# A change to a kernel

A Trainium2 kernel in Tile for eight cores. Each change is traced through the code before it is run; then its result is given, and at the end why.

## The inputs

From the reference program:

~~~python
D_MODEL = 1024
BATCH = 1
SEQ = 2048
DEPTH = 1
CHUNK = 64
Q_BLOCK = 128
EPS = 1e-6
MASK_VALUE = -1e30
MIN_FORGET = 1e-6
D_MIX = D_MODEL
S5_WIDTH = D_MIX // 4
DIFF_WIDTH = 3 * D_MIX // 8
HGRN_WIDTH = D_MIX - S5_WIDTH - DIFF_WIDTH
S5_GROUP = 16
S5_GROUPS = S5_WIDTH // S5_GROUP
S5_STATE = 64
S5_DT_MIN = 1e-3
S5_DT_MAX = 1e-1
DIFF_HEADS = 6
DIFF_VDIM = DIFF_WIDTH // DIFF_HEADS
DIFF_QKDIM = DIFF_VDIM // 2
HGRN_HEADS = 6
HGRN_DIM = HGRN_WIDTH // HGRN_HEADS
D_FF = 2816
CONV_WIDTH = 3
IN_SIZES = (S5_WIDTH,
            DIFF_WIDTH, DIFF_WIDTH, DIFF_WIDTH,
            HGRN_WIDTH, HGRN_WIDTH, HGRN_WIDTH, HGRN_WIDTH)
D_IN = sum(IN_SIZES)
kernel_name = "hybrid_s5_diffattn_hgrn2_convffn"
_first_inputs = setup_float32
_narrow_inputs = setup_float32
~~~

The reference program's inputs, by name, type and shape, before any split over the cores:

~~~text
x: bfloat16 [1, 2048, 1024]
norm_mix_g: bfloat16 [1, 1024]
w_in: bfloat16 [1, 1024, 2944]
s5_lambda_re: bfloat16 [1, 16, 64]
s5_lambda_im: bfloat16 [1, 16, 64]
s5_log_step: bfloat16 [1, 16]
s5_b_re: bfloat16 [1, 16, 64, 16]
s5_b_im: bfloat16 [1, 16, 64, 16]
s5_c_re: bfloat16 [1, 16, 16, 64]
s5_c_im: bfloat16 [1, 16, 16, 64]
s5_d: bfloat16 [1, 256]
s5_w_glu: bfloat16 [1, 256, 256]
diff_lambda_q1: bfloat16 [1, 32]
diff_lambda_k1: bfloat16 [1, 32]
diff_lambda_q2: bfloat16 [1, 32]
diff_lambda_k2: bfloat16 [1, 32]
diff_subln_g: bfloat16 [1, 64]
hgrn_lb_logits: bfloat16 [1, 384]
hgrn_norm_g: bfloat16 [1, 64]
w_out: bfloat16 [1, 1024, 1024]
norm_ffn_g: bfloat16 [1, 1024]
w_up: bfloat16 [1, 1024, 2816]
w_gate: bfloat16 [1, 1024, 2816]
conv_w: bfloat16 [1, 3, 2816]
conv_b: bfloat16 [1, 2816]
w_down: bfloat16 [1, 2816, 1024]
final_norm_g: bfloat16 [1024]
~~~

## The kernel

This version passes the check below. Parts that the changes do not touch are left out, as marked.

~~~python
import math
import ml_dtypes
import numpy as np
from concourse import mybir
import concourse.bass as bass
BF = mybir.dt.bfloat16
F32 = mybir.dt.float32
I32 = mybir.dt.int32
U16 = mybir.dt.uint16
ACT = mybir.ActivationFunctionType
ALU = mybir.AluOpType
AX = mybir.AxisListType
NC = 8
D = 1024
EPS = 1e-6
H = 6
C_U, C_Q, C_K, C_V = 0, 256, 640, 1024
C_HQ, C_HF, C_HI, C_HG = 1408, 1792, 2176, 2560
KW = H * 256
VW = H * 65
VX = 2 * VW + H
NT = 22
SLOPES = [2.0 ** (-8.0 * (i + 1) / H) for i in range(H)]
LEVELS = [64, 32, 16, 8]
def bf16(v):
    import struct
    u = struct.unpack("<I", struct.pack("<f", v))[0]
    u = (u + 0x7FFF + ((u >> 16) & 1)) & 0xFFFF0000
    return struct.unpack("<f", struct.pack("<I", u))[0]
M29 = 2.0 ** 29
TBW = 2060 - 768 + 64
ZO = TBW
KMC = 2 * VW
def core_tables():
# ... lines 35 to 39 left out
    for c in range(NC):
# ... lines 41 to 43 left out
        R = np.maximum(j[None, :] - i[:, None], 0).astype(np.float64)
# ... lines 45 to 96 left out
def input_shard_spec():
    ax = ("core_a", "core_b", "hbm")
    return {
        "s5_lambda_re": (None, ax, None),
        "s5_lambda_im": (None, ax, None),
        "s5_log_step": (None, ax),
        "s5_b_re": (None, ax, None, None),
        "s5_b_im": (None, ax, None, None),
        "s5_c_re": (None, ax, None, None),
        "s5_c_im": (None, ax, None, None),
    }
def kernel(tc, ins, outs):
    nc = tc.nc
    V, A, G, T, S = nc.vector, nc.scalar, nc.gpsimd, nc.tensor, nc.sync
# ... lines 111 to 117 left out
    with es:
# ... lines 119 to 124 left out
        def p1(name, shape, dt=F32):
            return ps1.tile(shape, dt, name=name, tag="p1")
        def p2(name, shape, dt=F32):
            return ps2.tile(shape, dt, name=name, tag="p2")
        def p3(name, shape, dt=F32):
            return ps3.tile(shape, dt, name=name, tag="p3")
        pa = p1
# ... lines 132 to 138 left out
        KN = 69
        A.preload_act_table_set("natural_log_exp_and_others")
        xc = mid.tile([128, 2, D], BF, name="xc")
# ... lines 142 to 150 left out
        hgt = pin.enter_context(tc.sbuf_pool(name="hgt", bufs=1, side="right"))
        xs = wip.tile([128, 2, D], BF, name="xs", tag="xs")
        tbf = cst.tile([128, TBW], BF, name="tbf")
        tf32 = cst.tile([128, 16], F32, name="tf32")
        rows1 = cst.tile([8, 128], BF, name="rows1")
        rows1d = cst.tile([2, 128], BF, name="rows1d")
        rows2 = cst.tile([96, 128], BF, name="rows2")
        def wtile(src, pool=None, after=None):
            t = (pool or wst).tile([128, 8, 256], BF, name="w", tag="w")
            if after is not None:
                G.tensor_copy(t[:, 0, 0:2], after)
            S.dma_start(out=t[:], in_=src)
            return t
        wi = {}
        def load_wi(j):
            n = min(256, 2944 - 256 * j)
            t = wst.tile([128, 8, 256], BF, name="w", tag="w")
            S.dma_start(out=t[:, :, 0:n], in_=w_in[0, :, 256 * j:256 * j + n].rearrange("(k p) f -> p k f", p=128))
            wi[j] = t
# ... lines 170 to 172 left out
        A.dma_start(out=rows1[0:8, :], in_=ins["norm_mix_g"][0, :].rearrange("(a b) -> a b", b=128))
# ... lines 174 to 176 left out
        A.dma_start(out=xs[:], in_=xv[bass.ds(pid, 1), :, :].rearrange("o (g p) d -> p (o g) d", p=128))
        for j in (1, 7, 8, 6, 10, 11, 9, 0):
            load_wi(j)
        sK = wip.tile([128, KW], BF, name="sK")
        sV = wip.tile([128, VX], BF, name="sV")
        kK = kvp.tile([128, NC, KW], BF, name="kK")
        kV = kvp.tile([128, NC, VX], BF, name="kV")
# ... lines 184 to 189 left out
        ident = tbf[:, 0:128]
# ... lines 191 to 197 left out
        Mk = cst.tile([128, H, 128], BF, name="Mk")
# ... lines 199 to 201 left out
        kvv = wip.tile([128, KN], F32, name="kvv")
        G.iota(kvv[:, 0:5], [[1, 5]], base=0, channel_multiplier=0, allow_small_or_imprecise_dtypes=True)
        G.iota(kvv[:, 5:69], [[4, 64]], base=4, channel_multiplier=0, allow_small_or_imprecise_dtypes=True)
        ABx = wip.tile([128, 2, 4, 32], BF, name="ABx")
        CAx = wip.tile([128, 2, 8, 32], BF, name="CAx")
        G.memset(ABx[:], 0.0)
        G.memset(CAx[:], 0.0)
        s5p = wip.tile([128, 3], BF, name="s5p")
# ... lines 210 to 213 left out
        braw = wip.tile([128, 2, 16], BF, name="braw")
        craw = wip.tile([32, 2, 64], BF, name="craw")
# ... lines 216 to 218 left out
        lamv = cst.tile([128, 4, 32], BF, name="lamv")
        sublng = cst.tile([128, 64], BF, name="sublng")
        hnorm = cst.tile([128, 64], BF, name="hnorm")
        wglu = cst.tile([128, 2, 256], BF, name="wglu")
        pc1 = cst.tile([128, 10], F32, name="pc1")
        pc2 = cst.tile([128, 96], F32, name="pc2")
# ... lines 225 to 229 left out
        mhalf = cst.tile([128, 16], F32, name="mhalf")
        V.memset(mhalf[:], -0.5)
        def rms_scale(dst, ss, n, width):
            V.tensor_scalar(ss, ss, 1.0 / width, EPS, op0=ALU.mult, op1=ALU.add)
            G.tensor_tensor(dst, ss, mhalf[:, 0:n], op=ALU.pow)
        epsc = cst.tile([128, 1], F32, name="epsc")
        V.memset(epsc[:], EPS)
        def rms_act(dst, ss, width):
            A.activation(ss, ss, ACT.Ln, scale=1.0 / width, bias=epsc[:])
            A.activation(dst, ss, ACT.Exp, scale=-0.5)
        def norm_transpose(xt, gcol, dst, pool):
            ss = sm.tile([128, 2], F32, name="ss")
            rr = sm.tile([128, 2], F32, name="rr")
# ... lines 243 to 246 left out
            xnt = pool.tile([128, 2, D], BF, name="xnt", tag="xnt", bufs=1)
# ... lines 248 to 253 left out
        hT = wip.tile([128, 8, 256], BF, name="hT")
        hsT = wip.tile([128, 8, 256], BF, name="hsT", tag="hsT")
        norm_transpose(xc, gmix, lambda g: hT[:, :, g * 128:(g + 1) * 128], wip)
        def proj_fm(col, src, n=256):
            j, o = col // 256, col % 256
            p = p1("pf", [128, 256])
            for k in range(8):
                T.matmul(p[:], lhsT=wi[j][:, k, o:o + 128], rhs=src[:, k, :], start=(k == 0), stop=(k == 7))
            return p
        def proj_tm(col, g, src, n=384):
            p = p1("ptm", [128, n])
            c0 = col
            while c0 < col + n:
                j, o = c0 // 256, c0 % 256
                m = min(256 - o, col + n - c0)
                for k in range(8):
                    T.matmul(p[:, c0 - col:c0 - col + m], lhsT=src[:, k, g * 128:(g + 1) * 128], rhs=wi[j][:, k, o:o + m],
                             start=(k == 0), stop=(k == 7))
                c0 += m
            return p
# ... lines 274 to 276 left out
        Qa = kvp.tile([128, H, 256], BF, name="Qa")
# ... lines 278 to 290 left out
        sq = hgt.tile([128, KW], BF, name="sqk", tag="dl", bufs=2)
        A.activation(sq[:], sK[:], ACT.Square)
        kn = sm.tile([128, H], F32, name="kn")
        pk1 = p2("pk1", [128, 1024])
        pk2 = p2("pk2", [128, 512])
        for n in range(3):
            T.matmul(pk1[:, n * 512:(n + 1) * 512] if n < 2 else pk2[:], lhsT=E1, rhs=sq[:, n * 512:(n + 1) * 512], start=True, stop=True)
        V.tensor_reduce(kn[:, 0:4], pk1[:].rearrange("p (h t) -> p h t", t=256), axis=AX.X, op=ALU.max)
        V.tensor_reduce(kn[:, 4:6], pk2[:].rearrange("p (h t) -> p h t", t=256), axis=AX.X, op=ALU.max)
# ... lines 300 to 313 left out
        G.dma_start(out=hnorm[:], in_=ins["hgrn_norm_g"][0, :].partition_broadcast(128))
        norm_transpose(xs, gmix, lambda g: hsT[:, :, g * 128:(g + 1) * 128], wip)
        scale = 32.0 ** -0.5
        for i in range(3):
            p = proj_fm(C_Q + 128 * i, hsT)
            for r in range(4):
                h, c = (4 * i + r) // 2, r % 2
                if r < 2:
                    V.tensor_scalar(Qa[64 * c:64 * c + 32, h, :], p[32 * r:32 * r + 32, :], scale, None, op0=ALU.mult)
                else:
                    A.mul(Qa[64 * c:64 * c + 32, h, :], p[32 * r:32 * r + 32, :], scale)
        s5f = wip.tile([128, 3], F32, name="s5f")
        V.tensor_copy(s5f[:], s5p[:])
        lre, lim = s5f[:, 0:1], s5f[:, 1:2]
        SBW, SFW = 640, 131
        s5s = hgp.tile([128, SBW], BF, name="s5s")
        s5t = hgp.tile([128, SFW], F32, name="s5t")
        s5sa = hgp.tile([128, NC, SBW], BF, name="s5sa")
        s5ta = hgp.tile([128, NC, SFW], F32, name="s5ta")
        def w1(name, shape, dt=F32):
            return wip.tile(shape, dt, name=name)
        def tt(o, a, b, op):
            V.tensor_tensor(o, a, b, op=op)
# ... lines 337 to 342 left out
        def wrap(t, n, nm):
            ti_ = w1("wi" + nm, [128, n], I32)
            tf_ = w1("wf" + nm, [128, n])
            V.tensor_copy(ti_[:], t)
            V.tensor_copy(tf_[:], ti_[:])
            tt(t, t, tf_[:], ALU.subtract)
            V.tensor_scalar(tf_[:], t, 0.5, None, op0=ALU.is_gt)
            tt(t, t, tf_[:], ALU.subtract)
            V.tensor_scalar(tf_[:], t, -0.5, None, op0=ALU.is_lt)
            tt(t, t, tf_[:], ALU.add)
# ... lines 353 to 366 left out
        sq = hgt.tile([128, KW], BF, name="sqq", tag="dl", bufs=2)
        qn = wip.tile([128, KW], BF, name="qn", tag="xnt")
        A.activation(sq[:], Qa[:].rearrange("p h t -> p (h t)"), ACT.Square)
        tiny = cst.tile([128, 1], F32, name="tiny")
        V.memset(tiny[:], 1e-30)
        pk1 = p2("pk1", [128, 1024])
        pk2 = p2("pk2", [128, 512])
        for n in range(3):
            T.matmul(pk1[:, n * 512:(n + 1) * 512] if n < 2 else pk2[:], lhsT=Eq, rhs=sq[:, n * 512:(n + 1) * 512], start=True, stop=True)
        for n in range(3):
            qnf = hgt.tile([128, 512], F32, name="qnf", tag="dl", bufs=2)
            A.activation(qnf[:], pk1[:, n * 512:(n + 1) * 512] if n < 2 else pk2[:], ACT.Ln, bias=tiny[:])
            A.activation(qn[:, n * 512:(n + 1) * 512], qnf[:], ACT.Exp, scale=0.5)
        pw = w1("pw", [128, 2, 6])
# ... lines 381 to 399 left out
        def cmul(ore, oim, are, aim, bre, bim, t):
            V.tensor_tensor(ore, are, bre, op=ALU.mult)
            V.tensor_tensor(t, aim, bim, op=ALU.mult)
            V.tensor_tensor(ore, ore, t, op=ALU.subtract)
            V.tensor_tensor(oim, are, bim, op=ALU.mult)
            V.tensor_tensor(t, aim, bre, op=ALU.mult)
            V.tensor_tensor(oim, oim, t, op=ALU.add)
# ... lines 407 to 409 left out
        Cc = w1("Cc", [128, 2, 16])
        p = p2("ct", [64, 2, 32], BF)
        for i in range(2):
            T.transpose(p[:, i], craw[:, i], ident[0:32, 0:32])
        V.tensor_copy(Cc[0:64], p[:, :, 0:16])
        V.tensor_copy(Cc[64:128], p[:, :, 16:32])
        AB = w1("AB", [128, 2, 4, 16])
        CA = w1("CA", [128, 2, 5, 16])
# ... lines 418 to 422 left out
        for e in range(2):
            pp = slice(64 * e, 64 * e + 64)
            cc_ = slice(16 * e, 16 * e + 16)
            V.tensor_copy(ABx[pp, :, :, cc_], AB[pp])
            V.tensor_copy(CAx[pp, 0, 3:8, cc_], CA[pp, 0])
            V.tensor_scalar(CAx[pp, 1, 3:8, cc_], CA[pp, 1], -1.0, None, op0=ALU.mult)
        V.tensor_copy(s5s[:, 384:640].rearrange("p (i r c) -> p i r c", i=2, r=4), CAx[:, :, 4:8, :])
        p = p2("wbt", [128, 2, 128], BF)
        for i in range(2):
            T.transpose(p[:, i], ABx[:, i].rearrange("p k c -> p (k c)"), ident)
        V.tensor_copy(s5s[:, 0:256], p[:].rearrange("p i n -> p (i n)"))
        p = p2("tpt", [128, 128])
        for k in range(4):
            for i in range(2):
# ... lines 437 to 444 left out
        def maxpass(h, Rm, Qbd, Z):
            mx = sm.tile([128, 4], F32, name="mx")
            Cht = wip.tile([128, 1024], F32, name="Ch", tag="xs")
            Ch = Cht[:, 0:512]
            G.tensor_scalar(Ch, Rm[:, 0:512], -2.0 * SLOPES[h], None, op0=ALU.mult)
            mp = sm.tile([128, 4, 2], F32, name="mp")
            for u in (3, 2, 1, 0):
                for b0 in range(0, u + 1, 2):
                    nbk = min(2, u + 1 - b0)
                    p = p2("sm", [128, 1024])
                    for bi in range(nbk):
                        r = b0 + bi
                        T.matmul(p[:, bi * 512:(bi + 1) * 512].rearrange("p (r t) -> p r t", r=2), lhsT=Qbd[:, h % 3, u],
                                 rhs=kK[:, 2 * r:2 * r + 2, h * 256:(h + 1) * 256], start=True, stop=True)
                    npl = nbk - 1 if b0 + nbk == u + 1 else nbk
                    if npl > 0:
                        V.tensor_reduce(mp[:, u, 0:1] if b0 == 0 else mp[:, u, 1:2], p[:, 0:512 * npl], axis=AX.X, op=ALU.max)
                    if u == 3 and b0 == 2:
                        V.tensor_tensor(mp[:, u, 0:1], mp[:, u, 0:1], mp[:, u, 1:2], op=ALU.max)
                    if npl < nbk:
                        V.tensor_tensor_reduce(p[:, 512 * npl:512 * nbk], p[:, 512 * npl:512 * nbk], Ch, 1.0,
                                               -3e38 if u == 0 else mp[:, u, 0:1], op0=ALU.add, op1=ALU.max,
                                               accum_out=mx[:, u:u + 1])
            V.tensor_scalar(mx[:], mx[:], -1.0, None, op0=ALU.mult)
            V.tensor_copy(Z[:, h, :, 4], mx[:])
            V.tensor_tensor(Z[:, h, :, 5], mx[:], Z[:, h, :, 4], op=ALU.subtract)
            p = p2("ra", [128, 2, 512])
            for c in range(2):
                for u in range(4):
                    T.matmul(p[64 * c + 32:64 * c + 64, c, u * 64:(u + 1) * 64], lhsT=Z[64 * c:64 * c + 64, h, u],
                             rhs=ident[64 * c:64 * c + 64, 64 * c:64 * c + 64], start=True, stop=True)
            for c in range(2):
                b = 64 * c + 32
                V.tensor_copy(Qa[b:b + 32, h, :], p[b:b + 32, c, 0:256])
        kmx = sm.tile([128, H], F32, name="kmx")
        V.tensor_reduce(kmx[:], kV[:, :, KMC:KMC + H].rearrange("p r h -> p h r"), axis=AX.X, op=ALU.max)
        V.tensor_scalar(kmx[:], kmx[:], 0.25, None, op0=ALU.mult)
        half = cst.tile([128, H], F32, name="half")
        V.memset(half[:], 0.5)
        G.tensor_tensor(kmx[:], kmx[:], half[:], op=ALU.pow)
        pk = wip.tile([128, H, 256], BF, name="pk", tag="hsT")
# ... lines 486 to 488 left out
        uq = wip.tile([128, H, 256], BF, name="uq", tag="xs")
# ... lines 490 to 492 left out
        Qaf = Qa[:].rearrange("p h t -> p (h t)")
        pk1 = p2("pk1", [128, 1024])
        pk2 = p2("pk2", [128, 512])
        gp = sm.tile([128, 4], F32, name="gp")
        for n in range(3):
            o_ = pk1[:, n * 512:(n + 1) * 512] if n < 2 else pk2[:]
            T.matmul(o_, lhsT=Es, rhs=pkf[:, n * 512:(n + 1) * 512], start=True, stop=False)
            T.matmul(o_, lhsT=Ia, rhs=Qaf[:, n * 512:(n + 1) * 512], start=False, stop=True)
        for o_, a, b in ((pk1[:], 0, 1024), (pk2[:], 1024, 1536)):
            for c in range(2):
                q32 = slice(64 * c + 32, 64 * c + 64)
                V.scalar_tensor_tensor(Qaf[q32, a:b], uqf[q32, a:b], -1.0, o_[q32, :], op0=ALU.mult, op1=ALU.add)
            V.tensor_tensor_reduce(o_, uqf[:, a:b], o_, 1.0, 0.0, op0=ALU.add, op1=ALU.max,
                                   accum_out=gp[:, a // 1024:a // 1024 + 1])
        V.tensor_tensor(gp[:, 2:3], gp[:, 0:1], gp[:, 1:2], op=ALU.max)
        fl = sm.tile([128, 1], BF, name="fl")
        V.tensor_scalar(fl[:], gp[:, 2:3], 66.0, None, op0=ALU.is_gt)
        onec = cst.tile([128, 1], BF, name="onec")
        V.memset(onec[:], 1.0)
        pfl = p2("pfl", [1, 1])
        T.matmul(pfl[:], lhsT=fl[:], rhs=onec[:], start=True, stop=True)
        fli = sm.tile([1, 1], I32, name="fli")
        V.tensor_copy(fli[:], pfl[:])
        def kblk(c, h, j):
            return kK[64 * c:64 * c + 64, j // 2, h * 256 + (j % 2) * 128:h * 256 + (j % 2) * 128 + 128]
        def vblk(h, j):
            o = (j % 2) * VW + h * 65
            return kV[:, j // 2, o:o + 65]
        PDs = [atp.tile([128, 2, 2, 8, 128], BF, name="PD%d" % i, bufs=1) for i in range(2)]
        for t in PDs:
# ... lines 523 to 525 left out
        with tc.If(unsafe > 0):
            if True:
                Rm = wip.tile([128, 1024], F32, name="Rm", tag="hsT")
                S.dma_start(out=Rm[:, 0:512], in_=rmd[bass.ds(pid, 1), :, :].rearrange("o p f -> p (o f)"))
                Zt = atp.tile([128, 768], BF, name="Zt", tag="PF")[:]
                S.dma_start(out=Zt, in_=bfd[:, ZO:ZO + 768])
                Z = Zt.rearrange("p (h u m) -> p h u m", h=H, u=4)
                Qb = [(atp, wip)[i].tile([128, 3, 4, 128], BF, name="Qb%d" % i, tag=("PF", "xnt")[i]) for i in range(2)]
# ... lines 534 to 543 left out
        ff = hgt.tile([128, 3, 256], F32, name="ff", tag="dl", bufs=2)
        kk = wip.tile([128, 3, 256], BF, name="kk", tag="sV")
        qq = wip.tile([128, 3, 256], BF, name="qq", tag="sK")
        vv = hgp.tile([128, 2, 384], BF, name="vv")
        sg = hgp.tile([128, 2, 384], BF, name="sg")
# ... lines 549 to 553 left out
        lf = hgt.tile([128, 3, 256], F32, name="lf", tag="dl", bufs=2)
        A.activation(lf[:], ff[:], ACT.Ln, bias=1.0)
        fo = hgt.tile([128, 768], BF, name="fo", tag="el", bufs=2)
        A.activation(fo[:], lf[:].rearrange("p i t -> p (i t)"), ACT.Exp, scale=-1.0)
        G.tensor_tensor(kk[:].rearrange("p i t -> p (i t)"), ff[:].rearrange("p i t -> p (i t)"), fo[:], op=ALU.mult)
        bb = hgt.tile([128, 3, 256], F32, name="bb")
        ones = cst.tile([128, 1], F32, name="ones")
# ... lines 561 to 569 left out
        for src in (qq, sg):
            sf_ = src[:].rearrange("p a b -> p (a b)")
            e1 = hgt.tile([128, 768], BF, name="e1", tag="el", bufs=2)
            e2 = hgt.tile([128, 768], F32, name="e2", tag="dl", bufs=2)
            e3 = hgt.tile([128, 768], BF, name="e3", tag="el", bufs=2)
# ... lines 575 to 580 left out
        for g in range(2):
            p = proj_tm(C_HI, g, hT)
            V.tensor_copy(vv[:, g], p[:])
        uT = hgp.tile([128, 2, 256], BF, name="uT")
        for i in range(2):
            p = proj_fm(C_U + 128 * i, hT)
            V.tensor_copy(uT[:, i], p[:])
        STW = 3 * 64 + 3 + 16
        st = hgp.tile([128, STW], F32, name="st")
        sta = hgp.tile([128, NC, STW], F32, name="sta")
# ... lines 591 to 594 left out
        m20 = cst.tile([128, 1], F32, name="m20")
        V.memset(m20[:], -29.0 * math.log(2.0))
        SM = hgp.tile([128, 2, 3, 2, 128], BF, name="SM")
        SB = hgp.tile([128, 2, 3, 128], BF, name="SB")
        def scores(lh, rh, li):
            for e in range(2):
                hp = slice(64 * e, 64 * e + 64)
                for i0, ni in ((0, 2), (2, 1)):
                    p = p1("hs", [128, 4, 128])
                    for i in range(i0, i0 + ni):
                        for g in range(2):
                            ts_ = slice(g * 128, (g + 1) * 128)
                            T.matmul(p[:, (i - i0) * 2 + g], lhsT=lh[hp, i, ts_], rhs=rh[hp, i, ts_], start=True, stop=True)
                    o_ = SM[:, e, i0:i0 + ni].rearrange("p i g t -> p (i g) t")
                    m_ = hm[:, li].unsqueeze(1).to_broadcast([128, 2 * ni, 128])
                    if li == 4:
                        V.tensor_tensor(o_, p[:, 0:2 * ni], m_, op=ALU.mult)
                    elif li <= 1:
                        hf = LEVELS[li]
                        for q0 in range(0, 128, 2 * hf):
                            A.copy(o_[q0:q0 + hf, :, q0 + hf:q0 + 2 * hf], p[q0:q0 + hf, 0:2 * ni, q0 + hf:q0 + 2 * hf])
                    else:
                        V.copy_predicated(o_, m_.bitcast(U16), p[:, 0:2 * ni])
        dl = hgt.tile([128, 768], F32, name="dl", tag="dl", bufs=2)
        bv = bbf.rearrange("p (n b) -> p n b", b=8)
        G.tensor_tensor(dl[:].rearrange("p (n b) -> p n b", b=8), bv, bv[:, :, 3:4].to_broadcast([128, 96, 8]), op=ALU.subtract)
        XD = hgt.tile([128, 3, 256], BF, name="XD", tag="X", bufs=2)
        XQ = hgt.tile([128, 3, 256], BF, name="XQ", tag="X", bufs=2)
        el = hgt.tile([128, 768], BF, name="el", tag="el", bufs=2)
        A.activation(el[:], dl[:], ACT.Exp, bias=m20[:])
        V.tensor_tensor(XQ[:].rearrange("p i t -> p (i t)"), el[:], qqf, op=ALU.mult)
        el = hgt.tile([128, 768], BF, name="el", tag="el", bufs=2)
        A.activation(el[:], dl[:], ACT.Exp, scale=-1.0)
        V.tensor_tensor(XD[:].rearrange("p i t -> p (i t)"), el[:], kkf, op=ALU.mult)
        scores(XD, XQ, 4)
        qe = hgp.tile([128, 3, 256], BF, name="qe")
        el = hgt.tile([128, 768], BF, name="el", tag="el", bufs=2)
        A.activation(el[:], bbf, ACT.Exp)
        V.tensor_tensor(qe[:].rearrange("p i t -> p (i t)"), el[:], qqf, op=ALU.mult)
        ke = hgt.tile([128, 3, 256], BF, name="ke", tag="X", bufs=2)
        el = hgt.tile([128, 768], BF, name="el", tag="el", bufs=2)
# ... lines 636 to 638 left out
        keT = hgt.tile([128, 2, 384], BF, name="keT", tag="el", bufs=2)
        for g in range(2):
            p = p1("ket", [128, 384], BF)
            for i in range(3):
                T.transpose(p[:, i * 128:(i + 1) * 128], ke[:, i, g * 128:(g + 1) * 128], ident)
            V.tensor_copy(keT[:, g], p[:])
        for i in range(3):
            p = p1("send", [128, 128])
            for g in range(2):
                T.matmul(p[:], lhsT=keT[:, g, i * 128:(i + 1) * 128], rhs=vv[:, g, i * 128:(i + 1) * 128],
                         start=(g == 0), stop=(g == 1))
            for e in range(2):
                V.tensor_copy(st[64 * e:64 * e + 64, i * 64:(i + 1) * 64], p[64 * e:64 * e + 64, 64 * e:64 * e + 64])
        U = hgp.tile([128, 8, 64], BF, name="U")
# ... lines 653 to 657 left out
        for i in range(2):
            for q in range(8):
                T.matmul(Xp[i][:, q], lhsT=s5sa[:, q, i * 128:(i + 1) * 128], rhs=U[:, q], start=True, stop=True)
        cph, sph = s5ta[:, :, 0:64], s5ta[:, :, 64:128]
        zin = hgp.tile([128, 2, 8, 64], F32, name="zin")
        zt = wip.tile([128, 2, 8, 64], F32, name="zt", tag="xs")
# ... lines 664 to 669 left out
        r4 = hgp.tile([128, 8, 64], F32, name="r4")
        V.tensor_copy(r4[:], s5ta[:, :, 128:129].to_broadcast([128, 8, 64]))
        V.memset(r4[:, :, 0:1], 0.0)
        zz = wip.tile([128, 2, 8, 64], F32, name="zz", tag="hsT")
# ... lines 674 to 677 left out
        te = hgt.tile([128, 8], F32, name="te")
# ... lines 679 to 683 left out
        for li, hf in enumerate([128] + LEVELS):
            B = 2 * hf
            nb = 768 // B
            dl = hgt.tile([128, 768], F32, name="dl", tag="dl", bufs=2)
            el = hgt.tile([128, 768], BF, name="el", tag="el", bufs=2)
            X = hgt.tile([128, 3, 256], BF, name="X", tag="X", bufs=2)
            bv = bbf.rearrange("p (n b) -> p n b", b=B)
            dv = dl[:].rearrange("p (n b) -> p n b", b=B)
            ev = el[:].rearrange("p (n b) -> p n b", b=B)
            xv_ = X[:].rearrange("p i t -> p (i t)").rearrange("p (n b) -> p n b", b=B)
            ref = bv[:, :, hf - 1:hf].to_broadcast([128, nb, hf])
            G.tensor_tensor(dv[:, :, 0:hf], ref, bv[:, :, 0:hf], op=ALU.subtract)
            G.tensor_tensor(dv[:, :, hf:B], bv[:, :, hf:B], ref, op=ALU.subtract)
            A.activation(el[:], dl[:], ACT.Exp)
            V.tensor_tensor(xv_[:, :, 0:hf], ev[:, :, 0:hf], kkf.rearrange("p (n b) -> p n b", b=B)[:, :, 0:hf], op=ALU.mult)
            V.tensor_tensor(xv_[:, :, hf:B], ev[:, :, hf:B], qqf.rearrange("p (n b) -> p n b", b=B)[:, :, hf:B], op=ALU.mult)
            if li == 0:
                for e in range(2):
                    hp = slice(64 * e, 64 * e + 64)
                    p = p1("h128", [128, 3, 128])
                    for i in range(3):
                        T.matmul(p[:, i], lhsT=X[hp, i, 0:128], rhs=X[hp, i, 128:256], start=True, stop=True)
                    A.copy(SB[:, e], p[:])
            else:
                scores(X, X, li - 1)
        pt = p1("pt2", [128, 98], BF)
        T.transpose(pt[:, 0:96], rows2[:], ident[0:96, 0:96])
        V.tensor_copy(pc2[:], pt[:, 0:96])
        pt = p1("pt3", [128, 2, 4], BF)
        T.transpose(pt[:, 0, 0:2], rows1d[:], ident[0:2, 0:2])
        V.tensor_copy(pc1[:, 8:10], pt[:, 0, 0:2])
        wof = []
        for k2 in range(4):
            t = wst.tile([128, 2, D], BF, name="w", tag="w")
            S.dma_start(out=t[:], in_=ins["w_out"][0, 256 * k2:256 * k2 + 256, :].rearrange("(k p) f -> p k f", p=128))
            wof.append(t)
        S.dma_start(out=wglu[:], in_=ins["s5_w_glu"][0].rearrange("(k p) f -> p k f", p=128))
        def wff_src(i):
            nm = ("w_up", "w_gate")[i % 2]
            return ins[nm][0, :, (i // 2) * 256:(i // 2 + 1) * 256].rearrange("(k p) f -> p k f", p=128)
        wfs = [wtile(wff_src(i)) for i in range(5)]
        sub8 = cst.tile([128, 64], F32, name="sub8")
        V.tensor_scalar(sub8[:], sublng[:], 0.8, None, op0=ALU.mult)
        mixT = atp.tile([128, 8, 256], BF, name="mixT", bufs=1)
        lam = cst.tile([128, 8], F32, name="lam")
        lp = cst.tile([128, 2, 32], F32, name="lp")
# ... lines 730 to 735 left out
        def hgrn_carry():
            dm = hgp.tile([128, 8, 3], F32, name="dm")
            G.tensor_tensor(dm[:], sta[:, :, 192:195], mless.unsqueeze(2).to_broadcast([128, 8, 3]), op=ALU.mult)
            G.tensor_tensor(dm[:], dm[:], mnot.unsqueeze(2).to_broadcast([128, 8, 3]), op=ALU.add)
            sf = sta[:, 0, 0:192]
            sin = sf.rearrange("p (i v) -> p i v", i=3)
            V.tensor_scalar(sf, sf, mless[:, 0:1], None, op0=ALU.mult)
            for r in range(1, NC - 1):
                V.tensor_tensor(sin, sin, dm[:, r].unsqueeze(2).to_broadcast([128, 3, 64]), op=ALU.mult)
                V.scalar_tensor_tensor(sf, sta[:, r, 0:192], mless[:, r:r + 1], sf, op0=ALU.mult, op1=ALU.add)
            sbd = hgt.tile([128, 3, 128], BF, name="sbd", tag="el", bufs=2)
            G.memset(sbd[:], 0.0)
            for e in range(2):
                G.tensor_copy(sbd[64 * e:64 * e + 64, :, 64 * e:64 * e + 64], sin[64 * e:64 * e + 64])
            return sbd
        def hgrn_out(sbd):
            Yc = hgt.tile([128, 2, 384], F32, name="Yc", tag="dl", bufs=2)
            for i in range(3):
                for g in range(2):
                    p = pa("ho", [128, 128])
                    T.matmul(p[:], lhsT=qe[:, i, g * 128:(g + 1) * 128], rhs=sbd[:, i], start=True, stop=False)
                    for e in range(2):
                        vs = slice(i * 128 + e * 64, i * 128 + e * 64 + 64)
                        if g == 1:
                            T.matmul(p[:, e * 64:e * 64 + 64], lhsT=SB[:, e, i], rhs=vv[:, 0, vs], start=False, stop=False)
                        T.matmul(p[:, e * 64:e * 64 + 64], lhsT=SM[:, e, i, g], rhs=vv[:, g, vs], start=False, stop=(e == 1))
                    A.copy(Yc[:, g, i * 128:(i + 1) * 128], p[:])
            sqc = hgt.tile([128, 2, 384], F32, name="sqc", tag="dl", bufs=2)
            ssx = sm.tile([128, 12], F32, name="ssx")
            rrx = sm.tile([128, 12], F32, name="rrx")
            A.activation(sqc[:], Yc[:], ACT.Square)
            V.tensor_reduce(ssx[:], sqc[:].rearrange("p g (h e) -> p (g h) e", e=64), axis=AX.X, op=ALU.add)
            rms_act(rrx[:], ssx[:], 64)
            V.tensor_tensor(Yc[:].rearrange("p g (h e) -> p (g h) e", e=64), Yc[:].rearrange("p g (h e) -> p (g h) e", e=64),
                            rrx[:].unsqueeze(2).to_broadcast([128, 12, 64]), op=ALU.mult)
            ycb = hgt.tile([128, 2, 384], BF, name="ycb", tag="X", bufs=2)
            V.tensor_tensor(ycb[:], Yc[:], sg[:], op=ALU.mult)
            return ycb
        def hgrn_fin(ycb):
            for g in range(2):
                p = p1("yct", [128, 3, 128], BF)
                for i in range(3):
                    T.transpose(p[:, i], ycb[:, g, i * 128:(i + 1) * 128], ident)
                A.copy(mixT[:, 5:8, g * 128:(g + 1) * 128], p[:])
        def s5_carry():
            M = wip.tile([128, 8, 2, 2, 8], F32, name="M", tag="CAx")
            stm = wip.tile([128, 8, 16], F32, name="stm", tag="ABx")
            G.tensor_tensor(stm[:], sta[:, :, 195:211], mless.unsqueeze(2).to_broadcast([128, 8, 16]), op=ALU.mult)
            xin = sm.tile([128, 2, 8], F32, name="xin")
            xn2 = sm.tile([128, 2, 2, 8], F32, name="xn2")
            xt8 = sm.tile([128, 8], F32, name="xt8")
            mlr = mless.unsqueeze(2).to_broadcast([128, 8, 8])
            are, aim = (s5ta[:, :, 129 + i].unsqueeze(1).to_broadcast([128, 8, 8]) for i in range(2))
            G.tensor_tensor(M[:, :, 0, 0], are, mlr, op=ALU.mult)
            G.tensor_tensor(M[:, :, 0, 0], M[:, :, 0, 0], mnot.unsqueeze(2).to_broadcast([128, 8, 8]), op=ALU.add)
            G.tensor_copy(M[:, :, 1, 1], M[:, :, 0, 0])
            G.tensor_tensor(M[:, :, 0, 1], aim, mlr, op=ALU.mult)
            G.tensor_scalar(M[:, :, 1, 0], M[:, :, 0, 1], -1.0, None, op0=ALU.mult)
            G.tensor_copy(xin[:], stm[:, 0].rearrange("p (i q) -> p i q", i=2))
            for r in range(1, NC - 1):
                G.tensor_tensor(xn2[:], M[:, r], xin[:].unsqueeze(2).to_broadcast([128, 2, 2, 8]), op=ALU.mult)
                G.tensor_tensor(xin[:], xn2[:, 0], xn2[:, 1], op=ALU.add)
                G.tensor_tensor(xin[:], xin[:], stm[:, r].rearrange("p (i q) -> p i q", i=2), op=ALU.add)
            zz = wip.tile([128, 2, 8, 64], F32, name="zz2", tag="hsT")
            zt = wip.tile([128, 2, 8, 64], F32, name="zt2", tag="xs")
            XP = wip.tile([128, 2, 8, 64], BF, name="XP", tag="hT")
            for i in range(2):
                G.tensor_tensor(xt8[:], s5ta[:, :, 128], xin[:, i], op=ALU.mult)
                G.tensor_tensor(zin[:, i, :, 0], zin[:, i, :, 0], xt8[:], op=ALU.add)
                G.tensor_copy(XP[:, i, :, 0], xin[:, i])
                V.tensor_tensor_scan(zz[:, i].rearrange("p q j -> p (q j)"), r4[:].rearrange("p q j -> p (q j)"),
                                     zin[:, i].rearrange("p q j -> p (q j)"), 0.0, op0=ALU.mult, op1=ALU.add)
            G.tensor_tensor(zt[:, 1], zz[:, 0], sph, op=ALU.mult)
            V.tensor_tensor(zin[:, 0], zz[:, 0], cph, op=ALU.mult)
            V.tensor_tensor(zt[:, 0], zz[:, 1], sph, op=ALU.mult)
            V.tensor_tensor(XP[:, 0, :, 1:64], zin[:, 0, :, 0:63], zt[:, 0, :, 0:63], op=ALU.subtract)
            V.tensor_tensor(zin[:, 1], zz[:, 1], cph, op=ALU.mult)
            V.tensor_tensor(XP[:, 1, :, 1:64], zin[:, 1, :, 0:63], zt[:, 1, :, 0:63], op=ALU.add)
            return XP, zt
        def sigm(o, a, sc=1.0):
            A.activation(o, a, ACT.Exp, scale=-sc)
            A.activation(o, o, ACT.Ln, bias=1.0)
            A.activation(o, o, ACT.Exp, scale=-1.0)
        def s5_out(XP, zt):
            py = pa("py", [128, 2, 256])
            pyv = py[:].rearrange("p f (j r) -> p f r j", r=4)
            for q in range(8):
                a, f = q % 4, q // 4
                for r in range(4):
                    o = pyv[32 * a:32 * a + 32, f, r]
                    tpz = (0, 32 * a)
                    T.matmul(o, lhsT=s5sa[:, q, 256 + r * 32:288 + r * 32], rhs=U[:, q], start=True, stop=False, tile_position=tpz)
                    T.matmul(o, lhsT=s5sa[:, q, 384 + r * 32:416 + r * 32], rhs=XP[:, 0, q], start=False, stop=False, tile_position=tpz)
                    T.matmul(o, lhsT=s5sa[:, q, 512 + r * 32:544 + r * 32], rhs=XP[:, 1, q], start=False, stop=True, tile_position=tpz)
            ysf = zt[:].rearrange("p i q j -> p (i q j)")[:, 0:512].rearrange("p (f t) -> p f t", f=2)
            zg = wip.tile([128, 2, 256], BF, name="zg", tag="xnt")
            for f in range(2):
                V.scalar_tensor_tensor(ysf[:, f], uT[:, f], pc1[:, 8 + f:9 + f], py[:, f], op0=ALU.mult, op1=ALU.add)
            y2 = wip.tile([128, 2, 256], F32, name="y2", tag="hsT")
            A.activation(y2[:], ysf, ACT.Square)
            V.scalar_tensor_tensor(y2[:], y2[:], 1.59576912161 / 0.0713548162726, ysf, op0=ALU.add, op1=ALU.mult)
            V.tensor_scalar(y2[:], y2[:], -40.0 / 0.0713548162726, 40.0 / 0.0713548162726, op0=ALU.max, op1=ALU.min)
            sigm(y2[:], y2[:], 0.0713548162726)
            V.tensor_tensor(zg[:], y2[:], ysf, op=ALU.mult)
            return zg
        def s5_fin(zg):
            for m in range(2):
                p = p1("glu", [128, 256])
                for k in range(2):
                    T.matmul(p[:], lhsT=wglu[:, k, m * 128:(m + 1) * 128], rhs=zg[:, k], start=(k == 0), stop=(k == 1))
                t = sm.tile([128, 256], F32, name="tg")
                V.tensor_scalar(t[:], p[:], -40.0, None, op0=ALU.max)
                sigm(t[:], t[:])
                V.tensor_tensor(mixT[:, m], t[:], zg[:, m], op=ALU.mult)
        pend = []
        def pop():
            if pend:
                pend.pop(0)()
        Yats = {}
        def pv(h, PF, PD, po, c):
            for g in range(2):
                for j in range(8 * g + 8):
                    if j < 8 * g:
                        w = PF[:, c, j]
                    else:
                        w = PD[:, c, g, j - 8 * g]
                    T.matmul(po[:, g * 2 + c, 0:65], lhsT=w, rhs=vblk(h, j),
                             start=(c == 0 and g == 0 and j == 0), stop=(c == 1 and g == 1 and j == 15))
        def head_out(h, po):
            e_ = h % 2
            if e_ == 0:
                Yats[h // 2] = atp.tile([128, 2, 128], F32, name="Yat")
            Yat = Yats[h // 2]
            rs = sm.tile([128, 4], F32, name="rs")
            t1 = sm.tile([128, 2, 64], F32, name="t1")
            pov = po[:].rearrange("p (g c) e -> p g c e", c=2)
            V.reciprocal(rs[:], po[:, :, 64])
            V.tensor_scalar(rs[:, 1:4:2], rs[:, 1:4:2], lam[:, 4:5], None, op0=ALU.mult)
            ya = Yat[:, :, e_ * 64:(e_ + 1) * 64]
            V.tensor_tensor(ya, pov[:, :, 0, 0:64], rs[:, 0:3:2].unsqueeze(2).to_broadcast([128, 2, 64]), op=ALU.mult)
            V.tensor_tensor(t1[:], pov[:, :, 1, 0:64], rs[:, 1:4:2].unsqueeze(2).to_broadcast([128, 2, 64]), op=ALU.mult)
            V.tensor_tensor(ya, ya, t1[:], op=ALU.subtract)
            if e_ == 1:
                kt = h // 2
                sq = atp.tile([128, 2, 128], F32, name="sqa", bufs=1)
                ssx = sm.tile([128, 4], F32, name="ssa")
                rrx = sm.tile([128, 4], F32, name="rra")
                V.tensor_tensor(sq[:], Yat[:], Yat[:], op=ALU.mult)
                V.tensor_reduce(ssx[:], sq[:].rearrange("p g (h e) -> p (g h) e", e=64), axis=AX.X, op=ALU.add)
                rms_act(rrx[:], ssx[:], 64)
                yb = atp.tile([128, 2, 128], BF, name="yb")
                for g in range(2):
                    for e in range(2):
                        V.scalar_tensor_tensor(yb[:, g, e * 64:e * 64 + 64], Yat[:, g, e * 64:e * 64 + 64],
                                               rrx[:, 2 * g + e:2 * g + e + 1], sub8[:], op0=ALU.mult, op1=ALU.mult)
                return yb
        yRs = {}
        def pair_send(kt, yb):
            p = p3("ybt", [128, 2, 128], BF)
            for g in range(2):
                T.transpose(p[:, g], yb[:, g], ident)
            yS = atp.tile([128, 8, 32], BF, name="yS")
            yR = atp.tile([128, 8, 32], BF, name="yR")
            V.tensor_copy(yS[:].rearrange("p s a -> p (s a)"), p[:].rearrange("p g t -> p (g t)"))
            with tc.collective(replica_groups=groups, shared_outs=[yR[:]], sems=1) as cc:
                (r_,) = cc.sems
                cc.remote_dma_broadcast_einops(yR[:], yS[:], remote_sem=r_, rearrange="R P S F -> S P R F")
                cc.wait_inc(r_, 16, acquire=[yR[:]])
            yRs[kt] = yR
        def pair_recv(kt):
            V.tensor_copy(mixT[:, 2 + kt].rearrange("p (a r) -> p r a", r=8), yRs[kt][:])
        def finish_head(h, po):
            yb = head_out(h, po)
            if yb is not None and h < H - 1:
                pend.extend([lambda: None] * 2)
                pend.append(lambda: pair_send(h // 2, yb))
                pend.extend([lambda: None] * 3)
                pend.append(lambda: pair_recv(h // 2))
            elif yb is not None:
                pair_send(h // 2, yb)
                pair_recv(h // 2)
        msx = ExitStack()
        msx.enter_context(tc.manual_schedule(engines={mybir.EngineType.PE}))
        for h in range(H):
            if h == 0:
                xp_ = s5_carry()
                sbd_ = hgrn_carry()
            PF = atp.tile([128, 2, 8, 128], BF, name="PF")
            PD = PDs[h % 2]
            def tri(dst, a, first=True, last=True):
                for d in range(2):
                    for u in range(2):
                        for c in range(2):
                            cp = slice(64 * c, 64 * c + 64)
                            T.matmul(dst[c][:, 2 * d + u], lhsT=kblk(c, h, 8 * d + 2 * a + u),
                                     rhs=Qa[cp, h, 128 * d + 32 * a:128 * d + 128],
                                     start=(first and d == 0 and u == 0), stop=False)
                for d in range(2):
                    for c in range(2):
                        cp = slice(64 * c, 64 * c + 64)
                        T.matmul(dst[c][:, 2 * d:2 * d + 2, 0:32], lhsT=Mk[cp, h], rhs=pat[cp], start=False, stop=(last and d == 1))
            pf = [p2("st", [128, 8, 128]) for c in range(2)]
            for j in range(8):
                for c in range(2):
                    T.matmul(pf[c][:, j], lhsT=kblk(c, h, j), rhs=Qa[64 * c:64 * c + 64, h, 128:256],
                             start=(j % 4 == 0), stop=(j % 4 == 3))
            for c in range(2):
                A.activation(PF[:, c], pf[c][:], ACT.Exp)
            pop()
            p = p2("st", [128, 2, 4, 128])
            tri([p[:, c] for c in range(2)], 0)
            A.activation(PD[:, :, :, 0:2].rearrange("p c d j q -> p (c d) (j q)"),
                         p[:].rearrange("p c (d u) q -> p (c d) (u q)", u=2), ACT.Exp)
            pop()
            p = p2("st", [128, 2, 512])
            tri([p[:, c, 0:384].rearrange("p (b q) -> p b q", q=96) for c in range(2)], 1)
            for c in range(2):
                A.activation(PD[:, c, :, 2:4, 32:128], p[:, c, 0:384].rearrange("p (d u q) -> p d u q", d=2, u=2), ACT.Exp)
            pop()
            p = p2("st", [128, 2, 512])
            pzs = [[p[:, c, o:o + 4 * w].rearrange("p (b q) -> p b q", b=4) for c in range(2)] for w, o in ((64, 0), (32, 256))]
            for a_ in (2, 3):
                tri(pzs[a_ - 2], a_, first=(a_ == 2), last=(a_ == 3))
            for a_ in (2, 3):
                for c in range(2):
                    A.activation(PD[:, c, :, 2 * a_:2 * a_ + 2, 32 * a_:128],
                                 pzs[a_ - 2][c].rearrange("p (d u) q -> p d u q", d=2), ACT.Exp)
            pop()
            po = p3("po", [128, 4, 66])
            pend.insert(0, lambda h=h, PF=PF, PD=PD, po=po: pv(h, PF, PD, po, 0))
            pend.insert(1, lambda h=h, PF=PF, PD=PD, po=po: (pv(h, PF, PD, po, 1), finish_head(h, po)))
            if h == 3:
                zg_ = s5_out(*xp_)
            if h == 4:
                ycb_ = hgrn_out(sbd_)
            if h == H - 1:
                s5_fin(zg_)
                hgrn_fin(ycb_)
                pin.close()
                hgs.close()
                xmp = es.enter_context(tc.sbuf_pool(name="xmp", bufs=1))
                gfin = xmp.tile([128, D], BF, name="gfin")
                G.dma_start(out=gfin[:], in_=ins["final_norm_g"][:].partition_broadcast(128))
                wsx = ExitStack()
                wsb = wsx.enter_context(tc.sbuf_pool(name="wsb", bufs=12, reuse_waits="tile"))
                with tc.high_priority():
                    while pend:
                        pop()
        wfs += [wtile(wff_src(i), wsb, after=yRs[2][:, 0, 0:2]) for i in range(5, 9)]
        xm = xmp.tile([128, 2, D], F32, name="xm")
        ops = [p2("op", [128, D]) for g in range(2)]
        for ks in ((-1, 0, 1, 5, 6, 7, 2, 3), (4,)):
            for g in range(2):
                for n in range(2):
                    for k in ks:
                        ns = slice(n * 512, (n + 1) * 512)
                        if k < 0:
                            T.matmul(ops[g][:, ns], lhsT=ident, rhs=xc[:, g, ns], start=True, stop=False)
                        else:
                            T.matmul(ops[g][:, ns], lhsT=mixT[:, k, g * 128:(g + 1) * 128],
                                     rhs=wof[k // 2][:, k % 2, ns], start=False, stop=(k == 4))
        msx.close()
        atx.close()
        ph1.close()
        fin = es.enter_context(tc.sbuf_pool(name="fin", bufs=1, side="right", reuse_waits="tile"))
        h2 = xmp.tile([128, 8, 258], BF, name="h2")
        ss = sm.tile([128, 2], F32, name="ss")
        rr = sm.tile([128, 2], F32, name="rr")
        xnt = xmp.tile([128, 2, D], BF, name="xnt")
        for g in range(2):
            A.activation(xnt[:, g], ops[g][:], ACT.Square, accum_out=ss[:, g:g + 1])
            rms_act(rr[:, g:g + 1], ss[:, g:g + 1], D)
        for g in range(2):
            if g == 0:
                V.tensor_scalar(xnt[:, g], ops[g][:], rr[:, g:g + 1], None, op0=ALU.mult)
            else:
                A.activation(xnt[:, g], ops[g][:], ACT.Copy, scale=rr[:, g:g + 1])
            tp = p1("tp", [128, 8, 128], BF)
            for k in range(8):
                T.transpose(tp[:, k], xnt[:, g, k * 128:(k + 1) * 128], ident)
            V.tensor_tensor(h2[:, :, 2 + g * 128:2 + (g + 1) * 128], tp[:], gffn.unsqueeze(2).to_broadcast([128, 8, 128]), op=ALU.mult)
        for g in range(2):
            A.copy(xm[:, g], ops[g][:])
        hs_ = fin.tile([128, 16], BF, name="hs_")
        halo = fin.tile([128, 9, 16], BF, name="halo")
# ... lines 1021 to 1027 left out
        act = fin.tile([128, NT, 256], BF, name="act")
# ... lines 1029 to 1031 left out
        for q in range(11):
            t = fin.tile([128, 2, D], BF, name="wd", tag="wd", bufs=11)
            G.tensor_copy(t[:, 0, 0:2], halo[:, 1, 0:2])
            S.dma_start(out=t[:], in_=ins["w_down"][0, q * 256:(q + 1) * 256, :].rearrange("(k p) f -> p k f", p=128))
            wds.append(t)
        cb = pc2[:, 8:30]
        cw = [pc2[:, 30 + 22 * w:52 + 22 * w] for w in range(3)]
        for t in range(NT):
            wup, wgt = wfs[2 * (t // 2)], wfs[2 * (t // 2) + 1]
            cs = slice((t % 2) * 128, (t % 2) * 128 + 128)
            if t % 2 == 0:
                pug = p2("pug", [128, 2, 512])
                pu = pug[:, 0, 0:258]
                pg = pug[:, 1, 0:256]
            else:
                pu = p1("pu", [128, 258])[:]
                pg = p3("pg", [128, 256])[:]
# ... lines 1049 to 1052 left out
            u2 = fin.tile([128, 256], F32, name="u2", bufs=3)
# ... lines 1054 to 1056 left out
            ge = fin.tile([128, 256], BF, name="ge", bufs=3)
# ... lines 1058 to 1061 left out
        oall = oap.tile([128, 2, NC, D], BF, name="oall")
        for g in range(2):
            p = p2("dn", [128, D])
            for n in range(2):
                for t in range(NT):
# ... lines 1067 to 1069 left out
            ss = sm.tile([128, 1], F32, name="ssf")
            rr = sm.tile([128, 1], F32, name="rrf")
            scr = p2("scr", [128, D])
            A.activation(scr[:], xm[:, g], ACT.Square, accum_out=ss[:])
            rms_scale(rr[:], ss[:], 1, D)
            of = fin.tile([128, D], BF, name="of", bufs=2)
# ... lines 1076 to 1082 left out
~~~

## The check

Each version is built for the chip and then run in the instruction-level simulator with its race detector on. The run must end, and the outputs must be finite and agree with the reference within bounds. A version can fail by a data race, a semaphore race, a deadlock, NaN or inf, wrong values, a read of memory that it has not written, or a refusal by the build. The simulator fills memory that was never written with NaN and refuses most reads of bytes that still belong to an earlier tile. Tile gives a tile its slot at its first write; tiles of one tag take their slots in the order in which the code first writes them, while other ready work may be reordered; a deadlock over slots is found when the kernel is built.

## Change 1, to the kernel above

~~~diff
--- before.py
+++ after.py
@@ -748,18 +748,23 @@
             for e in range(2):
                 G.tensor_copy(sbd[64 * e:64 * e + 64, :, 64 * e:64 * e + 64], sin[64 * e:64 * e + 64])
             return sbd
-        def hgrn_out(sbd):
-            Yc = hgt.tile([128, 2, 384], F32, name="Yc", tag="dl", bufs=2)
-            for i in range(3):
-                for g in range(2):
-                    p = pa("ho", [128, 128])
-                    T.matmul(p[:], lhsT=qe[:, i, g * 128:(g + 1) * 128], rhs=sbd[:, i], start=True, stop=False)
-                    for e in range(2):
-                        vs = slice(i * 128 + e * 64, i * 128 + e * 64 + 64)
-                        if g == 1:
-                            T.matmul(p[:, e * 64:e * 64 + 64], lhsT=SB[:, e, i], rhs=vv[:, 0, vs], start=False, stop=False)
-                        T.matmul(p[:, e * 64:e * 64 + 64], lhsT=SM[:, e, i, g], rhs=vv[:, g, vs], start=False, stop=(e == 1))
-                    A.copy(Yc[:, g, i * 128:(i + 1) * 128], p[:])
+        hs5 = {}
+        def ho_part(i):
+            sbd = hs5["sbd"]
+            if i == 0:
+                hs5["Yc"] = hgt.tile([128, 2, 384], F32, name="Yc", tag="dl", bufs=2)
+            Yc = hs5["Yc"]
+            for g in range(2):
+                p = pa("ho", [128, 128])
+                T.matmul(p[:], lhsT=qe[:, i, g * 128:(g + 1) * 128], rhs=sbd[:, i], start=True, stop=False)
+                for e in range(2):
+                    vs = slice(i * 128 + e * 64, i * 128 + e * 64 + 64)
+                    if g == 1:
+                        T.matmul(p[:, e * 64:e * 64 + 64], lhsT=SB[:, e, i], rhs=vv[:, 0, vs], start=False, stop=False)
+                    T.matmul(p[:, e * 64:e * 64 + 64], lhsT=SM[:, e, i, g], rhs=vv[:, g, vs], start=False, stop=(e == 1))
+                A.copy(Yc[:, g, i * 128:(i + 1) * 128], p[:])
+        def hgrn_norm():
+            Yc = hs5["Yc"]
             sqc = hgt.tile([128, 2, 384], F32, name="sqc", tag="dl", bufs=2)
             ssx = sm.tile([128, 12], F32, name="ssx")
             rrx = sm.tile([128, 12], F32, name="rrx")
@@ -770,8 +775,9 @@
                             rrx[:].unsqueeze(2).to_broadcast([128, 12, 64]), op=ALU.mult)
             ycb = hgt.tile([128, 2, 384], BF, name="ycb", tag="X", bufs=2)
             V.tensor_tensor(ycb[:], Yc[:], sg[:], op=ALU.mult)
-            return ycb
-        def hgrn_fin(ycb):
+            hs5["ycb"] = ycb
+        def hgrn_fin():
+            ycb = hs5["ycb"]
             for g in range(2):
                 p = p1("yct", [128, 3, 128], BF)
                 for i in range(3):
@@ -847,10 +853,33 @@
                 V.tensor_scalar(t[:], p[:], -40.0, None, op0=ALU.max)
                 sigm(t[:], t[:])
                 V.tensor_tensor(mixT[:, m], t[:], zg[:, m], op=ALU.mult)
-        pend = []
+        ops = []
+        def op_part(g, ks):
+            if len(ops) <= g:
+                ops.append(p2("op", [128, D]))
+            for n in range(2):
+                for k in ks:
+                    ns = slice(n * 512, (n + 1) * 512)
+                    if k < 0:
+                        T.matmul(ops[g][:, ns], lhsT=ident, rhs=xc[:, g, ns], start=True, stop=False)
+                    else:
+                        T.matmul(ops[g][:, ns], lhsT=mixT[:, k, g * 128:(g + 1) * 128],
+                                 rhs=wof[k // 2][:, k % 2, ns], start=False, stop=(k == 4))
+        plan = {}
+        SIDE = 4
+        def s5_o():
+            hs5["zg"] = s5_out(*xp_)
+        side = [s5_o, lambda: ho_part(0), lambda: ho_part(1), lambda: ho_part(2), hgrn_norm,
+                lambda: None, lambda: s5_fin(hs5["zg"]), lambda: hgrn_fin()]
+        slot = [0]
+        def at(n, f):
+            plan.setdefault(slot[0] + n, []).append(f)
         def pop():
-            if pend:
-                pend.pop(0)()
+            for f in plan.pop(slot[0], []):
+                f()
+            slot[0] += 1
+            if h >= SIDE and side:
+                side.pop(0)()
         Yats = {}
         def pv(h, PF, PD, po, c):
             for g in range(2):
@@ -907,19 +936,19 @@
         def finish_head(h, po):
             yb = head_out(h, po)
             if yb is not None and h < H - 1:
-                pend.extend([lambda: None] * 2)
-                pend.append(lambda: pair_send(h // 2, yb))
-                pend.extend([lambda: None] * 3)
-                pend.append(lambda: pair_recv(h // 2))
+                at(3, lambda: pair_send(h // 2, yb))
+                at(9, lambda: pair_recv(h // 2))
             elif yb is not None:
+                op_part(0, (-1, 0, 1, 5, 6, 7, 2))
                 pair_send(h // 2, yb)
+                op_part(1, (-1, 0, 1, 5, 6, 7, 2))
                 pair_recv(h // 2)
         msx = ExitStack()
         msx.enter_context(tc.manual_schedule(engines={mybir.EngineType.PE}))
         for h in range(H):
             if h == 0:
                 xp_ = s5_carry()
-                sbd_ = hgrn_carry()
+                hs5["sbd"] = hgrn_carry()
             PF = atp.tile([128, 2, 8, 128], BF, name="PF")
             PD = PDs[h % 2]
             def tri(dst, a, first=True, last=True):
@@ -962,15 +991,11 @@
                                  pzs[a_ - 2][c].rearrange("p (d u) q -> p d u q", d=2), ACT.Exp)
             pop()
             po = p3("po", [128, 4, 66])
-            pend.insert(0, lambda h=h, PF=PF, PD=PD, po=po: pv(h, PF, PD, po, 0))
-            pend.insert(1, lambda h=h, PF=PF, PD=PD, po=po: (pv(h, PF, PD, po, 1), finish_head(h, po)))
-            if h == 3:
-                zg_ = s5_out(*xp_)
-            if h == 4:
-                ycb_ = hgrn_out(sbd_)
+            at(0, lambda h=h, PF=PF, PD=PD, po=po: pv(h, PF, PD, po, 0))
+            at(1, lambda h=h, PF=PF, PD=PD, po=po: (pv(h, PF, PD, po, 1), finish_head(h, po)))
             if h == H - 1:
-                s5_fin(zg_)
-                hgrn_fin(ycb_)
+                while side:
+                    side.pop(0)()
                 pin.close()
                 hgs.close()
                 xmp = es.enter_context(tc.sbuf_pool(name="xmp", bufs=1))
@@ -979,21 +1004,12 @@
                 wsx = ExitStack()
                 wsb = wsx.enter_context(tc.sbuf_pool(name="wsb", bufs=12, reuse_waits="tile"))
                 with tc.high_priority():
-                    while pend:
+                    while plan:
                         pop()
         wfs += [wtile(wff_src(i), wsb, after=yRs[2][:, 0, 0:2]) for i in range(5, 9)]
         xm = xmp.tile([128, 2, D], F32, name="xm")
-        ops = [p2("op", [128, D]) for g in range(2)]
-        for ks in ((-1, 0, 1, 5, 6, 7, 2, 3), (4,)):
-            for g in range(2):
-                for n in range(2):
-                    for k in ks:
-                        ns = slice(n * 512, (n + 1) * 512)
-                        if k < 0:
-                            T.matmul(ops[g][:, ns], lhsT=ident, rhs=xc[:, g, ns], start=True, stop=False)
-                        else:
-                            T.matmul(ops[g][:, ns], lhsT=mixT[:, k, g * 128:(g + 1) * 128],
-                                     rhs=wof[k // 2][:, k % 2, ns], start=False, stop=(k == 4))
+        for g in range(2):
+            op_part(g, (3, 4))
         msx.close()
         atx.close()
         ph1.close()
~~~

### Trace

1. The diff, hunk by hunk.
 - `hgrn_out(sbd)` becomes `ho_part(i)` and `hgrn_norm()`. State goes through dict `hs5`; tags `dl`, `X`, `p1` and the `sm` tiles `ssx`/`rrx`.
 - `hgrn_fin` reads `hs5["ycb"]` (tag `p1`, `mixT[:, 5:8]`).
 - `pend` is replaced by `plan`, `slot`, `at`, `side` and a new `pop`; `op_part` is new, and list `ops` now starts empty (tag `p2`, `xc`, `mixT`, `wof`).
 - `finish_head` uses `at(3)` and `at(9)`; the last head calls `op_part` around `pair_send`.
 - `sbd_` becomes `hs5["sbd"]`.
 - The `pend.insert` lines become `at(0)`/`at(1)`; the `h == 3` and `h == 4` calls go; `while side` and `while plan` are added.
 - The output projection after the loop shrinks to `op_part(g, (3, 4))`.

2. Slot arithmetic. Each head has four `pop()` calls, so at the end of head h `slot[0]` = 4(h+1). `at(0)` puts `pv(...,0)` in slot 4(h+1), and `at(1)` puts `pv(...,1)` plus `finish_head` in 4(h+1)+1. `pop` increments `slot[0]` after the loop, so an `at(n)` made inside slot s lands in s+n.
 - Head 0: pv in 4 and 5.
 - Head 1: pv in 8 and 9; `pair_send(0)` in 12; `pair_recv(0)` in 18.
 - Head 3: pv in 16 and 17; `pair_send(1)` in 20; `pair_recv(1)` in 26.
 - Head 5: pv in 24 and 25.
 
 Can an entry be lost because its slot has already passed? The only `at(0)` comes from the head body, before that slot is popped; entries made inside a pop use n of 3 or 9. None is skipped, and `while plan` ends after slots 24, 25 and 26.

3. Side work. `if h >= SIDE and side` fires in heads 4 and 5, slots 16 to 23, eight pops for eight entries: `s5_o` 16, `ho_part` 17 to 19, `hgrn_norm` 20, an empty entry 21, `s5_fin` 22, `hgrn_fin` 23. The trailing `while side` finds nothing. `h` inside `pop` is the kernel's loop variable, 5 during the drain. `xp_` and `hs5["sbd"]` are set at h == 0; `hs5["Yc"]` is set at slot 17 and read at 18 to 20; `hs5["zg"]` is set at 16 and read at 22; `hs5["ycb"]` is set at 20 and read at 23. Every name exists before its first read.

4. Does side work outlive its pools? `pin.close()` and `hgs.close()` stand after `while side`, and all tiles of `hgt`, `wip` and `hgp` are used by slot 23 or earlier. What the drain newly reads is `xc`, `wof` and `mixT`, which the removed projection also read after those two closes; `atx.close()` and `ph1.close()` still come after the last `op_part`.

5. SBUF tags. `sbd` holds one `el` slot from head 0 to `ho_part(2)`, and no printed line takes `el` in between. `Yc` takes one `dl` slot at 17 and `sqc` the other at 20; with `bufs=2` both are live together and no third is requested. `ycb` is the only new `X` tile there. `zg` (tag `xnt`) and `y2` (tag `hsT`) have no competitor before slot 22. No tag cycle arises.

6. Tag `p1`, in order of first write: `py`, six `ho`, two `glu`, two `yct`. Each is emptied by V or A work that depends only on earlier PE instructions. PE is in code order under `manual_schedule`, so even a single slot only stalls. Accumulation inside `ho` and `py` keeps its start/stop flags and its order.

7. Tag `p3`. Slot 12 holds `pair_send(0)` first (appended during slot 9) and then `pv` of head 2 (appended at the end of head 2). The `tile()` call of head 2's `po` precedes that of `ybt`, yet `ybt` is written first. Does that cross the slots? A tile gets its slot at its first write, so `ybt` goes first, is emptied by `V.tensor_copy(yS...)`, and `po` follows. `ybt` needs `yb`, made by head 1's `head_out` from a `po` completed in slot 9. The chain runs forward only; slot 20 repeats it for pair 1 and head 4.

8. `yR` order. `pair_send(2)` at slot 25 precedes `pair_recv(1)` at 26 in code. Could `yR` for pair 2 overwrite pair 1's unread data? Formerly `pair_recv(1)` was the seventh entry appended in slot 17 and was pushed back by two inserts, twice, to slot 28, also behind `pair_send(2)` at 25; the crossing is therefore not new. Independently, Tile holds a slot until all accessors are done, and the V copy of pair 1 needs no later PE work, so V can take it ahead of pair 2's copy. The three collectives keep their order 0, 1, 2, and each keeps its own `cc.wait_inc(r_, 16, ...)`.

9. `mixT` contents at `op_part(0, (-1, 0, 1, 5, 6, 7, 2))` in slot 25: rows 0 and 1 come from `s5_fin` (22), 5 to 7 from `hgrn_fin` (23), and 2 from `pair_recv(0)` (18). Row 3 is written only in slot 26. Is it read too early? The early list omits 3; it appears in `op_part(g, (3, 4))` after the drain, when slot 26 has been traced. Row 4 comes from `pair_recv(2)` at the end of slot 25. Every read has its writer earlier in code, and Tile supplies the waits.

10. PSUM for `op`. `[128, D]` in F32 is 4096 bytes, two banks, and each n writes 512 columns, one bank. The Trainium skill's PSUM page says a `first_mm` matmul clears the bits of the whole bank over the quadrants written. Here k = -1 with `start=True` comes once per bank, and the later (3, 4) call uses `start=False`. What runs on PE between the two calls is the `ybt` transposes in a `p3` tile and the other `op` tile: different banks. No other `p2` tile is written before the post-loop norm reads. The sum is the same set of nine terms: -1, 0, 1, 5, 6, 7, 2, then 3, 4, with stop at k == 4.

11. Slots for `op`: `pf = [p2("st"...) for c in range(2)]` shows at least two `p2` buffers. Head 5's last `st` tiles are freed by A exps issued before the drain, which depend on no later PE instruction. `op_part(0)` ahead of the `ybt` transposes therefore waits on nothing behind it; `op_part(1)` takes the second buffer. `ops` has two entries when the norm reads `ops[g][:]`.

12. Weighing. The pool depths of `ps1`, `ps3` and `atp` are in left-out lines, but every chain runs forward even at the smallest depth the printed code permits. The riskiest new access is the early read of `mixT` in slot 25 beside the late `pair_recv(1)`; it is closed by the list `(-1, 0, 1, 5, 6, 7, 2)`, which leaves 3 to the call after the drain. Next is the `ybt`/`po` order, closed by slot at first write. The forecast is a pass.

Verdict before the run: it passes the check (chance of passing: 88 in 100).

### Result

The version passed the check.

## Why change 1 passed

A near version read memory that it had not written, or went out of bounds:

~~~text
concourse.bass_interp.WorkerFailure: Worker process crashed during simulation: 1 (exit code 1), 2 (exit code 1), 3 (exit code 1), 4 (exit code 1), 5 (exit code 1), 6 (exit code 1), 7 (exit code 1), 8 (exit code 1)
Worker 1 raised RuntimeError: Attempt to read data for sbuf tensor mixT_1390 (id: 175) accessed memory that's uninitialized
(The other workers' errors are in this exception's `raised`, and on stderr.)
~~~

From that version to this one (the hunks that bear on the fault; one other is left out):

~~~diff
--- before.py
+++ after.py
@@ -872,7 +872,11 @@
         side = [s5_o, lambda: ho_part(0), lambda: ho_part(1), lambda: ho_part(2), hgrn_norm,
                 lambda: None, lambda: s5_fin(hs5["zg"]), lambda: hgrn_fin()]
+        slot = [0]
+        def at(n, f):
+            plan.setdefault(slot[0] + n, []).append(f)
         def pop():
-            if pend:
-                pend.pop(0)()
+            for f in plan.pop(slot[0], []):
+                f()
+            slot[0] += 1
             if h >= SIDE and side:
                 side.pop(0)()
@@ -933,12 +937,10 @@
             yb = head_out(h, po)
             if yb is not None and h < H - 1:
-                pend.extend([lambda: None] * 4)
-                pend.append(lambda: pair_send(h // 2, yb))
-                pend.extend([lambda: None] * 3)
-                pend.append(lambda: pair_recv(h // 2))
+                at(3, lambda: pair_send(h // 2, yb))
+                at(9, lambda: pair_recv(h // 2))
             elif yb is not None:
-                op_part(0, (-1, 0, 1, 5, 6, 7, 2, 3))
+                op_part(0, (-1, 0, 1, 5, 6, 7, 2))
                 pair_send(h // 2, yb)
-                op_part(1, (-1, 0, 1, 5, 6, 7, 2, 3))
+                op_part(1, (-1, 0, 1, 5, 6, 7, 2))
                 pair_recv(h // 2)
         msx = ExitStack()
@@ -990,6 +992,6 @@
             pop()
             po = p3("po", [128, 4, 66])
-            pend.insert(0, lambda h=h, PF=PF, PD=PD, po=po: pv(h, PF, PD, po, 0))
-            pend.insert(1, lambda h=h, PF=PF, PD=PD, po=po: (pv(h, PF, PD, po, 1), finish_head(h, po)))
+            at(0, lambda h=h, PF=PF, PD=PD, po=po: pv(h, PF, PD, po, 0))
+            at(1, lambda h=h, PF=PF, PD=PD, po=po: (pv(h, PF, PD, po, 1), finish_head(h, po)))
             if h == H - 1:
                 while side:
@@ -1003,10 +1005,10 @@
                 wsb = wsx.enter_context(tc.sbuf_pool(name="wsb", bufs=12, reuse_waits="tile"))
                 with tc.high_priority():
-                    while pend:
+                    while plan:
                         pop()
         wfs += [wtile(wff_src(i), wsb, after=yRs[2][:, 0, 0:2]) for i in range(5, 9)]
         xm = xmp.tile([128, 2, D], F32, name="xm")
         for g in range(2):
-            op_part(g, (4,))
+            op_part(g, (3, 4))
         msx.close()
         atx.close()
~~~

It could most easily have broken at the early projection in the last `finish_head`, traced at slot 25, where PE reads `mixT` rows while later entries of the plan still have to write some of them.

The near version shows this. Its `pop()` took one entry at a time from `pend`, and each head put its two `pv` entries in front. Counting its pops, `op_part(0, (-1, 0, 1, 5, 6, 7, 2, 3))` ran in pop 25. Head 1's `pair_recv(0)` came only in pop 26, and head 3's `pair_recv(1)` in pop 35. So rows 2 and 3 of `mixT` had no writer earlier in the code. The message names only `mixT_1390` and uninitialized memory; the row read first is likely row 2, since the list puts 2 before 3.

Two changes prevent it now: the slot-numbered plan and the shorter early list. `at(9, lambda: pair_recv(h // 2))` fixes the slot: `pair_recv(0)` lands in 9 + 9 = 18, before 25, but `pair_recv(1)` in 17 + 9 = 26, after it. So the early list stops at 2, and row 3 is read in `op_part(g, (3, 4))`, after `while plan` is empty.

The deciding rule comes from the code and the message: Tile orders a read behind writes traced before it, so a read traced first finds nothing. In the passing kernel before change 1 the whole projection stood after the drain.

On a chip. No chip run of this version is shown, and a pass in the simulator leaves that open.

The trace in hindsight. Step 9 decided it, resting on the slot numbers of step 2.

Step 8 is false in three places. "to slot 28": with pops numbered alike, the old `pair_recv(1)` ran in 31, because head 1's entries still filled the queue. "the crossing is therefore not new": formerly `pair_send(1)` ran in 27, after `pair_send(2)` and `pair_recv(2)` in 25, so pair 1 held no unread data then; the crossing is new. "keep their order 0, 1, 2": the old order was 0, 2, 1.

Step 12's "every chain runs forward even at the smallest depth" was not shown for `atp`, whose depth is left out. The result settles that the build accepts the new order with the real depths, and that the reads of `mixT` find written data.

To carry over. When part of a sum is moved ahead of a queue's drain, number the slot of each row's writer and of the early read, and leave in the early list only rows whose writer comes first. In a one-entry-per-pop queue, count the entries that earlier heads left and those inserted in front.
